# A change to a kernel

A Trainium2 kernel in Tile for eight cores. Each change is traced through the code before it is run; then its result is given, and at the end why.

## The inputs

From the reference program:

~~~python
D_MODEL = 1024
BATCH = 1
SEQ = 1024
DEPTH = 1
MEM_LEN = 256
CONV_CH = D_MODEL
CONV_K = 31
DIFF_HEADS = D_MODEL // 128
DIFF_HEAD_DIM = 64
DIFF_V_DIM = 2 * DIFF_HEAD_DIM
DIFF_WIDTH = DIFF_HEADS * DIFF_V_DIM
X_HEADS = 4
X_HEAD_DIM = D_MODEL // X_HEADS
X_WIDTH = X_HEADS * X_HEAD_DIM
N_BRANCH = 3
Q_BLOCK = 128
IN_SIZES = (
    2 * CONV_CH,
    CONV_CH,
    DIFF_WIDTH,
    DIFF_WIDTH,
    DIFF_WIDTH,
    DIFF_WIDTH,
    X_WIDTH,
    X_WIDTH,
    N_BRANCH * D_MODEL,
)
IN_COLS = sum(IN_SIZES)
IN_SPLITS = tuple(int(c) for c in np.cumsum(IN_SIZES)[:-1])
kernel_name = "hybrid_conformer_diffattn_memxattn_gated"
_drawn_inputs = setup_float32
def setup_float32(seed: int = 0) -> dict:
    key = jax.random.key(0)
    ks = jax.random.split(key, 24)
    f32 = jnp.float32
    L, D = DEPTH, D_MODEL
    def nrm(k, shape, scale):
        return jax.random.normal(k, shape, f32) * scale
    def gain(k, shape):
        return 1.0 + 0.05 * jax.random.normal(k, shape, f32)
    return {
        "x": jax.random.normal(ks[0], (BATCH, SEQ, D), f32),
        "mem": jax.random.normal(ks[1], (BATCH, MEM_LEN, D), f32),
        "norm_g": gain(ks[2], (L, D)),
        "mem_norm_g": gain(ks[3], (L, D)),
        "w_in": nrm(ks[4], (L, D, IN_COLS), D ** -0.5),
        "conv_dw": nrm(ks[5], (L, CONV_K, CONV_CH), CONV_K ** -0.5),
        "conv_dw_b": nrm(ks[6], (L, CONV_CH), 0.02),
        "conv_ln_g": gain(ks[7], (L, CONV_CH)),
        "conv_ln_b": nrm(ks[8], (L, CONV_CH), 0.02),
        "w_conv_proj": nrm(ks[9], (L, CONV_CH, D), CONV_CH ** -0.5),
        "diff_qn_g": gain(ks[10], (L, DIFF_HEAD_DIM)),
        "diff_kn_g": gain(ks[11], (L, DIFF_HEAD_DIM)),
        "lambda_q1": nrm(ks[12], (L, DIFF_HEAD_DIM), 0.1),
        "lambda_k1": nrm(ks[13], (L, DIFF_HEAD_DIM), 0.1),
        "lambda_q2": nrm(ks[14], (L, DIFF_HEAD_DIM), 0.1),
        "lambda_k2": nrm(ks[15], (L, DIFF_HEAD_DIM), 0.1),
        "diff_subln_g": gain(ks[16], (L, DIFF_V_DIM)),
        "w_diff_proj": nrm(ks[17], (L, DIFF_WIDTH, D), DIFF_WIDTH ** -0.5),
        "w_mem_kv": nrm(ks[18], (L, D, 2 * X_WIDTH), D ** -0.5),
        "x_qn_g": gain(ks[19], (L, X_HEAD_DIM)),
        "x_kn_g": gain(ks[20], (L, X_HEAD_DIM)),
        "w_x_proj": nrm(ks[21], (L, X_WIDTH, D), X_WIDTH ** -0.5),
        "w_out": nrm(ks[22], (L, D, D), D ** -0.5),
    }
def setup_float32(seed=0):
    import zlib
    import numpy as np
    out = dict(_drawn_inputs(seed))
    spreads = {}
    factors = {'mem_norm_g': 8.0,
     'conv_dw_b': 7.5,
     'conv_ln_g': 15.86,
     'conv_ln_b': 41.654,
     'diff_qn_g': 4.55,
     'diff_kn_g': 4.884,
     'lambda_q1': 3.276,
     'lambda_q2': 200.0,
     'diff_subln_g': 13.503,
     'x_qn_g': 8.0,
     'x_kn_g': 8.0}
    for name, (base, spread) in spreads.items():
        noise = np.random.default_rng([zlib.crc32(name.encode()), seed]).standard_normal(out[name].shape)
        drawn = base * np.exp(spread * noise) if base else spread * noise
        out[name] = __import__('jax').numpy.asarray(drawn.astype(out[name].dtype))
    for name, factor in factors.items():
        out[name] = (out[name] * factor).astype(out[name].dtype)
    return out
def setup_inputs():
    return {k: jnp.asarray(v).astype(jnp.bfloat16) for k, v in setup_float32(0).items()}
~~~

## The kernel

This version passes the check below.

~~~python
import numpy as np
import concourse.bass as bass
from concourse import mybir
BF = mybir.dt.bfloat16
F32 = mybir.dt.float32
H16 = mybir.dt.float16
AF = mybir.ActivationFunctionType
OP = mybir.AluOpType
AX = mybir.AxisListType
G8 = ("core_a", "core_b", "hbm")
GROUPS = [list(range(8))]
SET_N = "natural_log_exp_and_others"
SET_S = "silu_and_others"
def input_shard_spec():
    return {
        "conv_dw": (None, None, G8),
        "conv_dw_b": (None, G8),
    }
def kernel(tc, ins, outs):
    nc = tc.nc
    out = outs[0]
    ds = bass.ds
    slopes = nc.inline_tensor(
        np.repeat((2.0 ** -np.arange(1, 9)).astype(np.float32)[:, None], 128, 1), name="slopes"
    )
    with (
        tc.sbuf_pool(name="persist", bufs=1) as P,
        tc.sbuf_pool(name="work", bufs=2) as W,
        tc.psum_pool(name="psum", bufs=1) as PS,
        tc.manual_schedule(),
    ):
        def mm(dt=F32):
            return PS.tile([128, 512] if dt == F32 else [128, 1024], dt, name="mm", tag="mm", bufs=3)
        def big(dt=F32):
            return PS.tile([128, 1024] if dt == F32 else [128, 2048], dt, name="s", tag="s", bufs=2)
        pid = nc.sync.partition_id()
        hoff = (pid // 2) * 256
        c128 = pid * 128
        pe_half = nc.tensor.partition_id() % 2
        hT = P.tile([128, 2, 8, 8, 64], H16, name="hT", tag="hT")
        cin = P.tile([128, 8, 2, 128], BF, name="cin")
        xin = P.tile([128, 8, 2, 64], BF, name="xin")
        din = P.tile([128, 8, 128], BF, name="din")
        xo = P.tile([128, 1024], BF, name="xo")
        xrows = ins["x"][0].rearrange("(h t) f -> h t f", h=2)
        for h in range(2):
            nc.sync.dma_start(out=xo[64 * h:64 * h + 64], in_=xrows[h, ds(pid * 64, 64)])
        memn = P.tile([128, 2, 1024], BF, name="memn", tag="e4", bufs=2)
        nc.sync.dma_start(out=memn[:], in_=ins["mem"][0].rearrange("(b p) f -> p b f", p=128))
        win = ins["w_in"][0].rearrange("(k p) c -> p k c", p=128)
        wkv = ins["w_mem_kv"][0].rearrange("(k p) c -> p k c", p=128)
        def load_w(name, src, width=128):
            t = P.tile([128, 8, width], BF, name=name, tag=f"w{width}", bufs=7 if width == 128 else 3)
            nc.sync.dma_start(out=t[:], in_=src)
            return t
        wxk = load_w("wxk", wkv[:, :, ds(hoff, 256)], 256)
        wxv = load_w("wxv", wkv[:, :, ds(1024 + hoff, 256)], 256)
        wb = load_w("wb", win[:, :, ds(1024 + c128, 128)])
        slope = P.tile([128, 1], F32, name="slope")
        nc.sync.dma_start(out=slope[:], in_=slopes[ds(pid, 1), :].rearrange("a p -> p a"))
        ident = P.tile([128, 128], BF, name="ident")
        nc.gpsimd.memset(ident[:], 1.0)
        nc.gpsimd.affine_select(out=ident[:], in_=ident[:], compare_op=OP.is_equal, fill=0.0, base=0,
                                pattern=[[-1, 128]], channel_multiplier=1)
        idh = P.tile([128, 128], H16, name="idh")
        nc.gpsimd.tensor_copy(idh[:], ident[:])
        eps6 = P.tile([128, 1], F32, name="eps6")
        nc.gpsimd.memset(eps6[:], 1e-6)
        eps5 = P.tile([128, 1], F32, name="eps5")
        nc.gpsimd.memset(eps5[:], 1e-5)
        vec = P.tile([128, 72], F32, name="vec")
        cols = {}
        def col(key):
            return vec[:, cols[key][0]:cols[key][0] + cols[key][1]]
        def vrows(specs, base):
            n = sum(k for _, _, k, _ in specs)
            t = P.tile([n, 128], BF, name=f"vr{base}")
            r0 = 0
            for eng, key, k, srcs in specs:
                w = 128 // len(srcs)
                for j, src in enumerate(srcs):
                    eng.dma_start(out=t[r0:r0 + k, w * j:w * j + w], in_=src)
                cols[key] = (base + r0, k)
                r0 += k
            return t, n
        def vk(key):
            return [ins[key][0].rearrange("(k p) -> k p", p=128)]
        vrA, nA = vrows([(nc.scalar, "norm_g", 8, vk("norm_g")), (nc.scalar, "mem_norm_g", 8, vk("mem_norm_g")),
                         (nc.scalar, "x_kn_g", 2, vk("x_kn_g"))], 0)
        nc.scalar.preload_act_table_set(SET_N)
        vrB, nB = vrows([(nc.scalar, "conv_dw", 31, [ins["conv_dw"][0]]), (nc.scalar, "conv_dw_b", 1, vk("conv_dw_b")),
                         (nc.gpsimd, "conv_ln_g", 8, vk("conv_ln_g")), (nc.gpsimd, "conv_ln_b", 8, vk("conv_ln_b")),
                         (nc.gpsimd, "x_qn_g", 2, vk("x_qn_g")), (nc.gpsimd, "diff_subln_g", 1, vk("diff_subln_g")),
                         (nc.gpsimd, "diff_qn_g", 1, [ins["diff_qn_g"][:]] * 2),
                         (nc.gpsimd, "diff_kn_g", 1, [ins["diff_kn_g"][:]] * 2)], nA)
        o256 = P.tile([128, 128], BF, name="o256")
        nc.gpsimd.memset(o256[:], 1.0 / 256)
        ng, mg, xkg = col("norm_g"), col("mem_norm_g"), col("x_kn_g")
        def rstd(dst, src, scale, eps):
            nc.scalar.activation(dst, src, AF.Ln, bias=eps[:], scale=scale)
            nc.scalar.activation(dst, dst, AF.Exp, scale=-0.5)
        with tc.collective(
            replica_groups=GROUPS,
            shared_outs=[hT[:], cin[:], xin[:], din[:]],
            sems=6,
            stream="main",
        ) as cc:
            sems = list(cc.sems)
            def bcast(dst, src, cc=cc, sems=sems, **pat):
                s = sems.pop(0)
                inc = cc.remote_dma_broadcast_einops(dst, src, remote_sem=s, **pat)
                cc.wait_inc(s, inc, acquire=[dst])
            pv = mm(BF)
            nc.tensor.transpose(pv[:, 0:nA], vrA[:], ident[0:nA, 0:nA])
            nc.vector.tensor_copy(vec[:, 0:nA], pv[:, 0:nA])
            junk = P.tile([128, 1024], BF, name="junk", tag="vn")
            ss = P.tile([128, 1], F32, name="ss")
            xh = P.tile([128, 1024], H16, name="xh", tag="xh")
            hs = P.tile([128, 2, 8, 64], H16, name="hs")
            nc.vector.tensor_tensor_reduce(junk[:], xo[:], xo[:], 1.0, 0.0, OP.mult, OP.add, ss[:])
            rstd(ss[:], ss[:], 1.0 / 1024, eps6)
            nc.vector.tensor_scalar(xh[:], xo[:], ss[:], None, OP.mult)
            ph = mm(H16)
            for k in range(8):
                nc.tensor.transpose(ph[:, k * 128:(k + 1) * 128], xh[:, k * 128:(k + 1) * 128], idh[:])
            phv = ph[:].rearrange("p (k h t) -> p k h t", k=8, h=2)
            for h in range(2):
                nc.vector.tensor_tensor(hs[:, h], phv[:, :, h], ng.unsqueeze(2).broadcast_to([128, 8, 64]), OP.mult)
                bcast(hT[:, h], hs[:, h], repeat="R p k t -> S p R k t")
            hown = P.tile([128, 8, 2, 64], H16, name="hown")
            for h in range(2):
                nc.gpsimd.tensor_copy(hown[:, :, h], hs[:, h])
            hown = hown[:].rearrange("p k h t -> p k (h t)")
            wa = P.tile([128, 8, 128], BF, name="wa", tag="w128", bufs=7)
            nc.vector.memset(wa[:, 0, 0:1], 0.0)
            nc.sync.dma_start(out=wa[:], in_=win[:, :, ds(c128, 128)])
            wcg = load_w("wcg", win[:, :, ds(2048 + c128, 128)])
            wdg = load_w("wdg", win[:, :, ds(6144 + c128, 128)])
            wxg = load_w("wxg", win[:, :, ds(8192 + hoff, 256)], 256)
            wq = load_w("wq", win[:, :, ds(3072 + c128, 128)])
            wk = load_w("wk", win[:, :, ds(4096 + c128, 128)])
            wv = load_w("wv", win[:, :, ds(5120 + c128, 128)])
            wxq = load_w("wxq", win[:, :, ds(7168 + hoff, 256)], 256)
            def load_big(src, n):
                t = P.tile([128, 8, 512], BF, name="wbig", tag="wbig", bufs=6)
                nc.sync.dma_start(out=t[:], in_=src[:, :, n * 512:(n + 1) * 512])
                return t
            wm = [[load_big(win[:, :, 9216 + 1024 * i:10240 + 1024 * i], n) for n in range(2)] for i in range(3)]
            wp = {(key, n): load_big(ins[key][0].rearrange("(k p) c -> p k c", p=128), n)
                  for key in ("w_x_proj", "w_conv_proj", "w_diff_proj", "w_out") for n in range(2)}
            mh = P.tile([128, 2, 1024], H16, name="mh", tag="e4", bufs=2)
            mT = P.tile([128, 8, 256], H16, name="mT", tag="e4", bufs=2)
            mss = P.tile([128, 2], F32, name="mss")
            junk2 = P.tile([128, 1024], BF, name="junk2", tag="kT")
            for b in range(2):
                nc.scalar.activation(junk2[:], memn[:, b], AF.Square, accum_out=mss[:, b:b + 1])
            rstd(mss[:], mss[:], 1.0 / 1024, eps6)
            pm = big(H16)
            for b in range(2):
                nc.vector.tensor_scalar(mh[:, b], memn[:, b], mss[:, b:b + 1], None, OP.mult)
            for k in range(8):
                for b in range(2):
                    nc.tensor.transpose(pm[:, k * 256 + b * 128:k * 256 + (b + 1) * 128],
                                        mh[:, b, k * 128:(k + 1) * 128], idh[:])
            for k in range(8):
                src = pm[:, k * 256:(k + 1) * 256]
                if k % 2:
                    nc.vector.tensor_scalar(mT[:, k], src, mg[:, k:k + 1], None, OP.mult)
                else:
                    nc.scalar.activation(mT[:, k], src, AF.Copy, scale=mg[:, k:k + 1])
            def norm256(pss, n, gcol, dst):
                pn = mm()
                for d in range(2):
                    sq = W.tile([128, 512], BF, name="sq")
                    nc.scalar.activation(sq[:, :n], pss[d], AF.Square)
                    nc.tensor.matmul(pn[:, :n], lhsT=o256[:], rhs=sq[:, :n], start=d == 0, stop=d == 1)
                rr = W.tile([128, 512], F32, name="rr")
                rstd(rr[:, :n], pn[:, :n], 1.0, eps6)
                for d in range(2):
                    nc.vector.scalar_tensor_tensor(dst[:, d], pss[d], gcol[:, d:d + 1], rr[:, :n], OP.mult, OP.mult)
            xkT = P.tile([128, 2, 256], H16, name="xkT")
            xvn = P.tile([128, 2, 256], BF, name="xvn")
            xkr = W.tile([128, 512], F32, name="xkr", tag="sb")
            def mem_k():
                pk = mm()
                for d in range(2):
                    for k in range(8):
                        nc.tensor.matmul(pk[:, d * 256:(d + 1) * 256], lhsT=wxk[:, k, d * 128:(d + 1) * 128],
                                         rhs=mT[:, k], start=k == 0, stop=k == 7)
                nc.vector.tensor_copy(xkr[:], pk[:])
            def mem_v():
                pvv = mm()
                for b in range(2):
                    for k in range(8):
                        nc.tensor.matmul(pvv[:, b * 256:(b + 1) * 256], lhsT=mT[:, k, b * 128:(b + 1) * 128],
                                         rhs=wxv[:, k], start=k == 0, stop=k == 7)
                nc.vector.tensor_copy(xvn[:].rearrange("p a b -> p (a b)"), pvv[:])
            pv2 = mm(BF)
            nc.tensor.transpose(pv2[:, 0:nB], vrB[:], ident[0:nB, 0:nB])
            nc.vector.tensor_copy(vec[:, nA:nA + nB], pv2[:, 0:nB])
            cb, lng, lnb, kg = col("conv_dw_b"), col("conv_ln_g"), col("conv_ln_b"), col("diff_kn_g")
            xqg = P.tile([128, 2], F32, name="xqg")
            sg, qg = P.tile([128, 1], F32, name="sg"), P.tile([128, 1], F32, name="qg")
            dwb = P.tile([128, 31], F32, name="dwb")
            nc.vector.tensor_scalar(dwb[:], col("conv_dw"), 0.5, None, OP.mult)
            nc.vector.tensor_scalar(qg[:], col("diff_qn_g"), -0.125, None, OP.mult)
            nc.vector.tensor_scalar(xqg[:], col("x_qn_g"), 1.0 / 16, None, OP.mult)
            nc.vector.tensor_scalar(sg[:], col("diff_subln_g"), 0.8, None, OP.mult)
            u = P.tile([128, 30 + 1024], BF, name="u")
            nc.gpsimd.memset(u[:, 0:30], 0.0)
            bo = P.tile([128, 128], BF, name="bo")
            nc.gpsimd.memset(bo[:], 0.0)
            nc.gpsimd.memset(bo[0:64, 0:64], 1.0 / 64)
            nc.gpsimd.memset(bo[64:128, 64:128], 1.0 / 64)
            o128 = P.tile([128, 128], BF, name="o128")
            nc.gpsimd.memset(o128[:], 1.0 / 128)
            o1k = P.tile([128, 128], BF, name="o1k")
            nc.gpsimd.memset(o1k[:], 1.0 / 1024)
            qz = P.tile([128, 2, 1024], H16, name="qz", tag="qz")
            nc.gpsimd.memset(qz[64:128, 0], 0.0)
            nc.gpsimd.memset(qz[0:64, 1], 0.0)
            lam4 = P.tile([128, 4, 64], BF, name="lam4")
            for i, nm in enumerate(("lambda_q1", "lambda_k1", "lambda_q2", "lambda_k2")):
                nc.gpsimd.dma_start(out=lam4[:, i], in_=ins[nm][0].partition_broadcast(128))
            diagw = P.tile([128, 31, 128], BF, name="diagw")
            for k in range(31):
                nc.gpsimd.tensor_scalar(diagw[:, k], ident[:], dwb[:, k:k + 1], 1.0, OP.mult, OP.mult)
            biasT = P.tile([128, 1024], F32, name="biasT")
            nc.gpsimd.iota(biasT[:], pattern=[[-1, 1024]], base=896, channel_multiplier=1,
                           allow_small_or_imprecise_dtypes=True)
            nc.gpsimd.tensor_scalar(biasT[:], biasT[:], slope[:], 0.0, OP.mult, OP.add)
            nc.gpsimd.affine_select(out=biasT[:], in_=biasT[:], compare_op=OP.is_ge, fill=1e30, base=896,
                                    pattern=[[-1, 1024]], channel_multiplier=1)
            def proj(w, h, ps):
                for k in range(8):
                    nc.tensor.matmul(ps, lhsT=w[:, k], rhs=hT[:, h, :, k, :], start=k == 0, stop=k == 7)
                return ps
            nc.scalar.preload_act_table_set(SET_S)
            cpk = P.tile([128, 8, 2, 128], BF, name="cpk")
            cpv = cpk[:].rearrange("p s c (h t) -> p s c h t", h=2)
            dgs = P.tile([128, 1024], BF, name="dgs")
            xgs = P.tile([128, 2, 512], BF, name="xgs")
            ths = []
            for h in range(2):
                ps = proj(wb, h, mm()[:])
                th = W.tile([128, 512], BF, name="th", tag="g", bufs=2)
                nc.scalar.activation(th[:], ps, AF.Tanh, scale=0.5)
                ths.append(th)
                (mem_k, mem_v)[h]()
            for h in range(2):
                ps = proj(wa, h, mm()[:])
                nc.vector.scalar_tensor_tensor(u[:, 30 + h * 512:30 + (h + 1) * 512], ths[h][:], 1.0, ps, OP.add, OP.mult)
            for h in range(2):
                ps = proj(wcg, h, mm()[:])
                nc.scalar.activation(cpv[:, :, 1, h, :], ps.rearrange("p (s t) -> p s t", s=8), AF.Silu)
            for h in range(2):
                ps = proj(wdg, h, mm()[:])
                nc.scalar.activation(dgs[:, h * 512:(h + 1) * 512], ps, AF.Silu)
            def xproj(w, d, ps):
                for k in range(8):
                    nc.tensor.matmul(ps, lhsT=w[:, k, d * 128:(d + 1) * 128],
                                     rhs=hT[:, ds(pe_half, 1), :, k, :].rearrange("p a r t -> p (a r) t"),
                                     start=k == 0, stop=k == 7)
                return ps
            for d in range(2):
                ps = xproj(wxg, d, mm()[:])
                nc.scalar.activation(xgs[:, d], ps, AF.Silu)
            nc.scalar.preload_act_table_set(SET_N)
            lj = P.tile([128, 64], F32, name="lj")
            ld = P.tile([128, 2], F32, name="ld")
            for i in range(2):
                nc.vector.tensor_tensor_reduce(lj[:], lam4[:, 2 * i], lam4[:, 2 * i + 1], 1.0, 0.0, OP.mult, OP.add,
                                               ld[:, i:i + 1])
            nc.scalar.activation(ld[:], ld[:], AF.Exp)
            nlam = P.tile([128, 1], F32, name="nlam")
            nc.vector.tensor_tensor(nlam[:], ld[:, 1:2], ld[:, 0:1], OP.subtract)
            nc.vector.tensor_scalar(nlam[:], nlam[:], -0.2, None, OP.add)
            kT = P.tile([128, 1024], H16, name="kT", tag="kT")
            vn = P.tile([128, 8, 128], BF, name="vn", tag="vn")
            sqs = {}
            def qk_a(w, h, ps):
                proj(w, h, ps)
                sq = W.tile([128, 512], BF, name="sq")
                nc.scalar.activation(sq[:], ps, AF.Square)
                return sq
            def qk_b(isq, h, ps, sq):
                sl = slice(h * 512, (h + 1) * 512)
                pn = PS.tile([128, 512], F32, name="po", tag="po", bufs=1)
                nc.tensor.matmul(pn[:], lhsT=bo[:], rhs=sq[:], start=True, stop=True)
                rr = W.tile([128, 512], F32, name="rr")
                rstd(rr[:], pn[:], 1.0, eps6)
                if isq:
                    for m in range(2):
                        p = slice(64 * m, 64 * m + 64)
                        nc.vector.scalar_tensor_tensor(qz[p, m, sl], ps[p, :], qg[p, :], rr[p, :], OP.mult, OP.mult)
                else:
                    nc.vector.scalar_tensor_tensor(kT[:, sl], ps, kg, rr[:], OP.mult, OP.mult)
            def v_a(hv):
                ps = proj(wv, hv, mm()[:])
                vt = W.tile([128, 512], BF, name="sq")
                nc.scalar.activation(vt[:], ps, AF.Copy)
                return vt
            def v_b(hv, vt):
                pt = mm(BF)
                for b in range(4):
                    nc.tensor.transpose(pt[:, b * 128:(b + 1) * 128], vt[:, b * 128:(b + 1) * 128], ident[:])
                nc.vector.tensor_copy(vn[:, 4 * hv:4 * hv + 4].rearrange("p a b -> p (a b)"), pt[:, 0:512])
            todo = [(wq, True, 0, lambda: big()[:, 0:512]), (wk, False, 0, lambda: big()[:, 0:512]),
                    (wq, True, 1, lambda: mm()[:]), (wk, False, 1, lambda: mm()[:])]
            prev = None
            for w, isq, h, alloc in todo:
                ps = alloc()
                sq = qk_a(w, h, ps)
                if prev:
                    qk_b(*prev)
                prev = (isq, h, ps, sq)
            vt0 = v_a(0)
            qk_b(*prev)
            vt1 = v_a(1)
            v_b(0, vt0)
            convp = {}
            def conv_part(h, k0, k1):
                if k0 == 0:
                    convp[h] = mm()
                ps = convp[h]
                for k in range(k0, k1):
                    nc.tensor.matmul(ps[:], lhsT=diagw[:, k], rhs=u[:, h * 512 + k:h * 512 + k + 512],
                                     start=k == 0, stop=k == 30)
                if k1 == 31:
                    nc.scalar.activation(cpv[:, :, 0, h, :], ps[:].rearrange("p (s t) -> p s t", s=8),
                                         AF.Identity, bias=cb)
                    if h == 1:
                        bcast(cin[:], cpk[:], rearrange="R p S c t -> S p R c t")
            xqT = P.tile([128, 2, 512], H16, name="xqT")
            xqp = {}
            def xq_part(d):
                xqp[d] = xproj(wxq, d, mm()[:])
                if d == 1:
                    norm256([xqp[0], xqp[1]], 512, xqg, xqT)
            xact = P.tile([128, 8, 2, 64], BF, name="xact")
            pT = P.tile([128, 2, 512], BF, name="pT", tag="pT")
            mst = {}
            def mem_S(b2):
                ps = mm()
                mx = W.tile([128, 2], F32, name="mx")
                l = W.tile([128, 2], F32, name="l")
                r = W.tile([128, 2], F32, name="r")
                pe = W.tile([128, 2, 256], BF, name="pe")
                pd = W.tile([128, 2, 128], BF, name="pd")
                for bb in range(2):
                    b = 2 * b2 + bb
                    for d in range(2):
                        nc.tensor.matmul(ps[:, bb * 256:(bb + 1) * 256], lhsT=xqT[:, d, b * 128:(b + 1) * 128],
                                         rhs=xkT[:, d], start=d == 0, stop=d == 1)
                nc.vector.tensor_reduce(mx[:], ps[:].rearrange("p (a b) -> p a b", a=2), AX.X, OP.max, negate=True)
                for bb in range(2):
                    nc.scalar.activation(pe[:, bb], ps[:, bb * 256:(bb + 1) * 256], AF.Exp,
                                         bias=mx[:, bb:bb + 1], accum_out=l[:, bb:bb + 1])
                nc.vector.reciprocal(r[:], l[:])
                for bb in range(2):
                    nc.vector.tensor_scalar(pd[:, bb], ident[:], r[:, bb:bb + 1], None, OP.mult)
                mst[b2] = (pe, pd)
            def mem_P(b2):
                pe, pd = mst[b2]
                pt = mm()
                for bb in range(2):
                    for kb in range(2):
                        nc.tensor.matmul(pt[:, kb * 256 + bb * 128:kb * 256 + (bb + 1) * 128],
                                         lhsT=pe[:, bb, kb * 128:(kb + 1) * 128], rhs=pd[:, bb],
                                         start=True, stop=True)
                nc.scalar.activation(pT[:, :, b2 * 256:(b2 + 1) * 256],
                                     pt[:].rearrange("p (a b) -> p a b", a=2), AF.Copy)
            def mem_V():
                for d in range(2):
                    ps = mm()
                    for kb in range(2):
                        nc.tensor.matmul(ps[:], lhsT=xvn[:, kb, d * 128:(d + 1) * 128], rhs=pT[:, kb],
                                         start=kb == 0, stop=kb == 1)
                    nc.vector.tensor_tensor(xact[:, :, d, :], ps[:].rearrange("p (s t) -> p s t", s=8),
                                            xgs[:, d].rearrange("p (s t) -> p s t", s=8), OP.mult)
                bcast(xin[:], xact[:], rearrange="R p S d t -> S p R d t")
            mraw = P.tile([128, 3, 1024], BF, name="mraw")
            def merge(i, n, on_act):
                ps = mm()
                for k in range(8):
                    nc.tensor.matmul(ps[:], lhsT=hown[:, k], rhs=wm[i][n][:, k], start=k == 0, stop=k == 7)
                dst = mraw[:, i, n * 512:(n + 1) * 512]
                if on_act:
                    nc.scalar.activation(dst, ps[:], AF.Copy)
                else:
                    nc.vector.tensor_copy(dst, ps[:])
            c1 = P.tile([128, 8, 128], F32, name="c1", tag="e4", bufs=2)
            cq = P.tile([128, 8, 128], BF, name="cq", tag="xh")
            lst = P.tile([128, 3, 128], F32, name="lst")
            def ln_a():
                nc.scalar.activation(cq[:], cin[:, :, 0], AF.Square)
            def ln_b():
                ps = mm()
                for r in range(8):
                    nc.tensor.matmul(ps[:, 0:128], lhsT=o1k[:], rhs=cin[:, r, 0], start=r == 0, stop=r == 7)
                for r in range(8):
                    nc.tensor.matmul(ps[:, 128:256], lhsT=o1k[:], rhs=cq[:, r], start=r == 0, stop=r == 7)
                nc.vector.tensor_copy(lst[:, 0], ps[:, 0:128])
                nc.vector.tensor_tensor(lst[:, 1], lst[:, 0], lst[:, 0], OP.mult)
                nc.vector.tensor_tensor(lst[:, 1], ps[:, 128:256], lst[:, 1], OP.subtract)
                nc.vector.tensor_scalar(lst[:, 1], lst[:, 1], 0.0, None, OP.max)
                rstd(lst[:, 1], lst[:, 1], 1.0, eps5)
                g = nc.gpsimd
                g.tensor_tensor(c1[:], cin[:, :, 0], lst[:, 0:1].broadcast_to([128, 8, 128]), OP.subtract)
                g.tensor_tensor(c1[:], c1[:], lst[:, 1:2].broadcast_to([128, 8, 128]), OP.mult)
                g.tensor_tensor(c1[:], c1[:], lng.unsqueeze(2).broadcast_to([128, 8, 128]), OP.mult)
                g.tensor_tensor(c1[:], c1[:], lnb.unsqueeze(2).broadcast_to([128, 8, 128]), OP.add)
            oT = P.tile([128, 1024], BF, name="oT")
            dact = P.tile([128, 8, 2, 64], BF, name="dact")
            ops_ = [None]
            st = {}
            def att_S(i):
                nk = 128 * (i + 1)
                pss = []
                for m in range(2):
                    ps = big()
                    for c in range(0, nk, 512):
                        n = min(512, nk - c)
                        nc.tensor.matmul(ps[:, c:c + n], lhsT=qz[:, m, i * 128:(i + 1) * 128], rhs=kT[:, c:c + n],
                                         start=True, stop=True)
                    pss.append(ps)
                st[i] = [pss]
            def att_X(i):
                nk = 128 * (i + 1)
                mn = W.tile([128, 2], F32, name="mn")
                l = W.tile([128, 2], F32, name="al")
                pm = []
                for m in range(2):
                    ps = st[i][0][m]
                    sb = W.tile([128, 1024], F32, name="sb", tag="sb")
                    nc.vector.tensor_tensor_reduce(sb[:, :nk], ps[:, :nk], biasT[:, 1024 - nk:], 1.0, 3e38,
                                                   OP.add, OP.min, mn[:, m:m + 1])
                    pb = W.tile([128, 1024], BF, name=f"pb{m}")
                    nc.scalar.activation(pb[:, :nk], sb[:, :nk], AF.Exp, scale=-1.0, bias=mn[:, m:m + 1],
                                         accum_out=l[:, m:m + 1])
                    pm.append(pb)
                st[i] = [pm, l]
            def att_B(i):
                nk = 128 * (i + 1)
                pm, l = st[i]
                r = W.tile([128, 2], F32, name="ar")
                nc.vector.reciprocal(r[:], l[:])
                nc.vector.tensor_tensor(r[:, 1:2], r[:, 1:2], nlam[:], OP.mult)
                a = W.tile([128, 1024], BF, name="t2")
                nc.vector.tensor_scalar(a[:, :nk], pm[1][:, :nk], r[:, 1:2], None, OP.mult)
                nc.vector.scalar_tensor_tensor(a[:, :nk], pm[0][:, :nk], r[:, 0:1], a[:, :nk], OP.mult, OP.add)
                st[i].append(a)
            def att_C(i):
                a = st[i][2]
                pt = mm(BF)
                for j in range(i + 1):
                    nc.tensor.transpose(pt[:, j * 128:(j + 1) * 128], a[:, j * 128:(j + 1) * 128], ident[:])
                aT = W.tile([128, 8, 128], BF, name="aT")
                nc.scalar.activation(aT[:, :i + 1], pt[:, :128 * (i + 1)].rearrange("p (j q) -> p j q", q=128), AF.Copy)
                st[i].append(aT)
            def att_D(i):
                aT = st[i][3]
                if i % 4 == 0:
                    ops_[0] = PS.tile([128, 512], F32, name="po", tag="po", bufs=1)
                po = ops_[0]
                for j in range(i + 1):
                    nc.tensor.matmul(po[:, (i % 4) * 128:(i % 4 + 1) * 128], lhsT=vn[:, j], rhs=aT[:, j],
                                     start=j == 0, stop=j == i)
            def att_N(h):
                sl = slice(h * 512, (h + 1) * 512)
                po = ops_[0]
                sq = W.tile([128, 512], BF, name="sq")
                nc.scalar.activation(sq[:], po[:], AF.Square)
                pn = mm()
                nc.tensor.matmul(pn[:], lhsT=o128[:], rhs=sq[:], start=True, stop=True)
                rr = W.tile([128, 512], F32, name="rr")
                rstd(rr[:], pn[:], 1.0, eps6)
                nc.vector.scalar_tensor_tensor(oT[:, sl], po[:], sg[:], rr[:], OP.mult, OP.mult)
                nc.vector.tensor_tensor(dact[:, :, h, :], oT[:, sl].rearrange("p (s t) -> p s t", s=8),
                                        dgs[:, sl].rearrange("p (s t) -> p s t", s=8), OP.mult)
                if h == 1:
                    bcast(din[:], dact[:].rearrange("p s h t -> p s (h t)"), rearrange="R p S t -> S p R t")
            cact = P.tile([128, 8, 128], BF, name="cact")
            xiv = P.tile([128, 8, 128], BF, name="xiv", tag="pT")
            acts = {"w_conv_proj": cact, "w_x_proj": xiv, "w_diff_proj": din}
            pps = {}
            def x_gather():
                for h in range(2):
                    nc.gpsimd.tensor_copy(
                        xiv[:].rearrange("p (j d) (h t) -> p j d h t", d=2, h=2)[:, :, :, h],
                        xin[:].rearrange("p (j h) d t -> p j h d t", h=2)[:, :, h])
            def pproj(key, n):
                ps = big()[:, 0:512] if key == "w_x_proj" else mm()[:]
                for k in range(8):
                    nc.tensor.matmul(ps, lhsT=acts[key][:, k], rhs=wp[key, n][:, k], start=k == 0, stop=k == 7)
                pps[key, n] = ps
            L = lambda f, *a: (lambda: f(*a))
            fill = {
                (0, 0): [L(v_b, 1, vt1), L(norm256, [xkr[:, 0:256], xkr[:, 256:512]], 256, xkg, xkT), L(xq_part, 0), L(xq_part, 1)], (0, 1): [],
                (1, 0): [L(merge, 0, 0, True)], (1, 1): [L(merge, 0, 1, False)],
                (2, 0): [L(conv_part, 0, 0, 8), L(mem_S, 0)], (2, 1): [L(conv_part, 0, 8, 16), L(mem_S, 1)],
                (3, 0): [L(conv_part, 0, 16, 24), L(mem_P, 0)], (3, 1): [L(conv_part, 0, 24, 31), L(mem_P, 1)],
                (4, 0): [L(conv_part, 1, 0, 8), mem_V], (4, 1): [L(conv_part, 1, 8, 16)],
                (5, 0): [L(conv_part, 1, 16, 24)], (5, 1): [L(conv_part, 1, 24, 31)],
                (6, 0): [L(merge, 1, 0, True)], (6, 1): [L(merge, 1, 1, False), ln_a],
                (7, 0): [L(merge, 2, 0, True), ln_b], (7, 1): [L(merge, 2, 1, False)],
                (8, 0): [x_gather, L(pproj, "w_x_proj", 0)], (8, 1): [L(pproj, "w_x_proj", 1)],
            }
            for i in range(9):
                if i < 8:
                    att_S(i)
                if i > 0:
                    att_B(i - 1)
                if i < 8:
                    att_X(i)
                for f in fill[i, 0]:
                    f()
                if i > 0:
                    att_C(i - 1)
                for f in fill[i, 1]:
                    f()
                if i > 0:
                    att_D(i - 1)
                if i in (4, 8):
                    att_N(i // 4 - 1)
            nc.scalar.preload_act_table_set(SET_S)
            nc.scalar.activation(c1[:], c1[:], AF.Silu)
            nc.vector.tensor_tensor(cact[:], c1[:], cin[:, :, 1], OP.mult)
            for i in (2, 0, 1):
                nc.scalar.activation(mraw[:, i], mraw[:, i], AF.Tanh, scale=0.5)
            ya = P.tile([128, 2, 512], F32, name="ya", tag="e4", bufs=2)
            yt = W.tile([128, 2, 512], F32, name="yt", tag="sb")
            yb = P.tile([128, 1024], BF, name="yb", tag="kT")
            def combine(key, mi, n):
                sl = slice(n * 512, (n + 1) * 512)
                first = key == "w_x_proj"
                dst = ya[:, n] if first else yt[:, n]
                nc.vector.scalar_tensor_tensor(dst, mraw[:, mi, sl], 1.0, pps[key, n], OP.add, OP.mult)
                if key == "w_conv_proj":
                    nc.vector.tensor_tensor(ya[:, n], ya[:, n], yt[:, n], OP.add)
                elif key == "w_diff_proj":
                    nc.vector.tensor_tensor(yb[:, sl], ya[:, n], yt[:, n], OP.add)
            for key, mi in (("w_x_proj", 2), ("w_conv_proj", 0), ("w_diff_proj", 1)):
                for n in range(2):
                    if key != "w_x_proj":
                        pproj(key, n)
                    combine(key, mi, n)
        yT = P.tile([128, 8, 128], BF, name="yT", tag="qz")
        for n in range(2):
            pt = mm(BF)
            for j in range(4):
                k = 4 * n + j
                nc.tensor.transpose(pt[:, j * 128:(j + 1) * 128], yb[:, k * 128:(k + 1) * 128], ident[:])
            nc.scalar.activation(yT[:, 4 * n:4 * n + 4], pt[:, 0:512].rearrange("p (j q) -> p j q", q=128), AF.Copy)
        oact = P.tile([128, 2, 512], BF, name="oact", tag="vn")
        oall = P.tile([128, 2, 8, 512], BF, name="oall", tag="hT")
        outv = out[0].rearrange("(h r t) f -> h t r f", h=2, r=8)
        with tc.collective(replica_groups=GROUPS, shared_outs=[oall[:]], sems=2, stream="outs") as cc2:
            sems2 = list(cc2.sems)
            for n in range(2):
                ps = mm()
                for k in range(8):
                    nc.tensor.matmul(ps[:], lhsT=yT[:, k], rhs=wp["w_out", n][:, k], start=k == 0, stop=k == 7)
                nc.vector.scalar_tensor_tensor(oact[:, n], ps[:], 0.5, xo[:, n * 512:(n + 1) * 512], OP.mult, OP.add)
                bcast(oall[:, n], oact[:, n], cc2, sems2, repeat="R p f -> S p R f")
                for h in range(2):
                    nc.sync.dma_start(out=outv[h, :, :, n * 512:(n + 1) * 512], in_=oall[64 * h:64 * h + 64, n])
~~~

## The check

Each version is built for the chip and then run in the instruction-level simulator with its race detector on. The run must end, and the outputs must be finite and agree with the reference within bounds. A version can fail by a data race, a semaphore race, a deadlock, NaN or inf, wrong values, a read of memory that it has not written, or a refusal by the build. The simulator fills memory that was never written with NaN and refuses most reads of bytes that still belong to an earlier tile. Tile gives a tile its slot at its first write; tiles of one tag take their slots in the order in which the code first writes them, while other ready work may be reordered; a deadlock over slots is found when the kernel is built. The race detector takes semaphore waits and drains, with what follows from them, as order. Queue order serves between TensorE's matmuls and transposes, except in the row-tile case below; on another engine it does not order a compute instruction's write after an earlier compute instruction's read, whatever the distance. It also counts as data races, when nothing orders them, two engines on one PSUM bank and 32-partition quadrant, reads included; two matmuls from different row tiles of one tiling mode into one bank and quadrant; and two Pool instructions in which different Q7 cores both read or both write the same 16 partitions, the cores being counted from each operand's start partition. A wait on an engine's compute instruction covers its earlier compute instructions. Most reads of SBUF or PSUM bytes last written under another tensor's name are refused, padding included.

## Change 1, to the kernel above

~~~diff
--- before.py
+++ after.py
@@ -50,7 +50,7 @@
         win = ins["w_in"][0].rearrange("(k p) c -> p k c", p=128)
         wkv = ins["w_mem_kv"][0].rearrange("(k p) c -> p k c", p=128)
         def load_w(name, src, width=128):
-            t = P.tile([128, 8, width], BF, name=name, tag=f"w{width}", bufs=7 if width == 128 else 3)
+            t = P.tile([128, 8, width], BF, name=name, tag=f"w{width}", bufs=7 if width == 128 else 4)
             nc.sync.dma_start(out=t[:], in_=src)
             return t
         wxk = load_w("wxk", wkv[:, :, ds(hoff, 256)], 256)
@@ -141,13 +141,21 @@
             wk = load_w("wk", win[:, :, ds(4096 + c128, 128)])
             wv = load_w("wv", win[:, :, ds(5120 + c128, 128)])
             wxq = load_w("wxq", win[:, :, ds(7168 + hoff, 256)], 256)
-            def load_big(src, n):
-                t = P.tile([128, 8, 512], BF, name="wbig", tag="wbig", bufs=6)
+            def load_big(src, n, tag="wbig", bufs=6):
+                t = P.tile([128, 8, 512], BF, name="wbig", tag=tag, bufs=bufs)
                 nc.sync.dma_start(out=t[:], in_=src[:, :, n * 512:(n + 1) * 512])
                 return t
             wm = [[load_big(win[:, :, 9216 + 1024 * i:10240 + 1024 * i], n) for n in range(2)] for i in range(3)]
-            wp = {(key, n): load_big(ins[key][0].rearrange("(k p) c -> p k c", p=128), n)
-                  for key in ("w_x_proj", "w_conv_proj", "w_diff_proj", "w_out") for n in range(2)}
+            wov = ins["w_out"][0].rearrange("(k p) c -> p k c", p=128)
+            wp = {}
+            for key in ("w_x_proj", "w_conv_proj"):
+                for n in range(2):
+                    wp[key, n] = load_big(ins[key][0].rearrange("(k p) c -> p k c", p=128), n)
+            wo = [load_w(f"wo{n}", wov[:, :, n * 256:(n + 1) * 256], 256) for n in range(4)]
+            diagw = P.tile([128, 32, 128], BF, name="diagw", tag="diagw")
+            for n in range(2):
+                wp["w_diff_proj", n] = load_big(ins["w_diff_proj"][0].rearrange("(k p) c -> p k c", p=128), n,
+                                                *((("diagw", 1),) if n == 0 else ((),))[0])
             mh = P.tile([128, 2, 1024], H16, name="mh", tag="e4", bufs=2)
             mT = P.tile([128, 8, 256], H16, name="mT", tag="e4", bufs=2)
             mss = P.tile([128, 2], F32, name="mss")
@@ -222,7 +230,6 @@
             lam4 = P.tile([128, 4, 64], BF, name="lam4")
             for i, nm in enumerate(("lambda_q1", "lambda_k1", "lambda_q2", "lambda_k2")):
                 nc.gpsimd.dma_start(out=lam4[:, i], in_=ins[nm][0].partition_broadcast(128))
-            diagw = P.tile([128, 31, 128], BF, name="diagw")
             for k in range(31):
                 nc.gpsimd.tensor_scalar(diagw[:, k], ident[:], dwb[:, k:k + 1], 1.0, OP.mult, OP.mult)
             biasT = P.tile([128, 1024], F32, name="biasT")
@@ -256,8 +263,8 @@
             for h in range(2):
                 ps = proj(wdg, h, mm()[:])
                 nc.scalar.activation(dgs[:, h * 512:(h + 1) * 512], ps, AF.Silu)
-            def xproj(w, d, ps):
-                for k in range(8):
+            def xproj(w, d, ps, k0=0, k1=8):
+                for k in range(k0, k1):
                     nc.tensor.matmul(ps, lhsT=w[:, k, d * 128:(d + 1) * 128],
                                      rhs=hT[:, ds(pe_half, 1), :, k, :].rearrange("p a r t -> p (a r) t"),
                                      start=k == 0, stop=k == 7)
@@ -379,11 +386,17 @@
                     nc.vector.tensor_tensor(xact[:, :, d, :], ps[:].rearrange("p (s t) -> p s t", s=8),
                                             xgs[:, d].rearrange("p (s t) -> p s t", s=8), OP.mult)
                 bcast(xin[:], xact[:], rearrange="R p S d t -> S p R d t")
+                x_gather()
             mraw = P.tile([128, 3, 1024], BF, name="mraw")
-            def merge(i, n, on_act):
-                ps = mm()
-                for k in range(8):
+            mps = {}
+            def merge(i, n, part, on_act):
+                if part == 0:
+                    mps[i, n] = mm()
+                ps = mps[i, n]
+                for k in range(4 * part, 4 * part + 4):
                     nc.tensor.matmul(ps[:], lhsT=hown[:, k], rhs=wm[i][n][:, k], start=k == 0, stop=k == 7)
+                if part == 0:
+                    return
                 dst = mraw[:, i, n * 512:(n + 1) * 512]
                 if on_act:
                     nc.scalar.activation(dst, ps[:], AF.Copy)
@@ -410,7 +423,6 @@
                 g.tensor_tensor(c1[:], c1[:], lst[:, 1:2].broadcast_to([128, 8, 128]), OP.mult)
                 g.tensor_tensor(c1[:], c1[:], lng.unsqueeze(2).broadcast_to([128, 8, 128]), OP.mult)
                 g.tensor_tensor(c1[:], c1[:], lnb.unsqueeze(2).broadcast_to([128, 8, 128]), OP.add)
-            oT = P.tile([128, 1024], BF, name="oT")
             dact = P.tile([128, 8, 2, 64], BF, name="dact")
             ops_ = [None]
             st = {}
@@ -475,8 +487,9 @@
                 nc.tensor.matmul(pn[:], lhsT=o128[:], rhs=sq[:], start=True, stop=True)
                 rr = W.tile([128, 512], F32, name="rr")
                 rstd(rr[:], pn[:], 1.0, eps6)
-                nc.vector.scalar_tensor_tensor(oT[:, sl], po[:], sg[:], rr[:], OP.mult, OP.mult)
-                nc.vector.tensor_tensor(dact[:, :, h, :], oT[:, sl].rearrange("p (s t) -> p s t", s=8),
+                oT = W.tile([128, 512], BF, name="oT", tag="g", bufs=2)
+                nc.vector.scalar_tensor_tensor(oT[:], po[:], sg[:], rr[:], OP.mult, OP.mult)
+                nc.vector.tensor_tensor(dact[:, :, h, :], oT[:].rearrange("p (s t) -> p s t", s=8),
                                         dgs[:, sl].rearrange("p (s t) -> p s t", s=8), OP.mult)
                 if h == 1:
                     bcast(din[:], dact[:].rearrange("p s h t -> p s (h t)"), rearrange="R p S t -> S p R t")
@@ -495,17 +508,23 @@
                     nc.tensor.matmul(ps, lhsT=acts[key][:, k], rhs=wp[key, n][:, k], start=k == 0, stop=k == 7)
                 pps[key, n] = ps
             L = lambda f, *a: (lambda: f(*a))
-            fill = {
-                (0, 0): [L(v_b, 1, vt1), L(norm256, [xkr[:, 0:256], xkr[:, 256:512]], 256, xkg, xkT), L(xq_part, 0), L(xq_part, 1)], (0, 1): [],
-                (1, 0): [L(merge, 0, 0, True)], (1, 1): [L(merge, 0, 1, False)],
-                (2, 0): [L(conv_part, 0, 0, 8), L(mem_S, 0)], (2, 1): [L(conv_part, 0, 8, 16), L(mem_S, 1)],
-                (3, 0): [L(conv_part, 0, 16, 24), L(mem_P, 0)], (3, 1): [L(conv_part, 0, 24, 31), L(mem_P, 1)],
-                (4, 0): [L(conv_part, 1, 0, 8), mem_V], (4, 1): [L(conv_part, 1, 8, 16)],
-                (5, 0): [L(conv_part, 1, 16, 24)], (5, 1): [L(conv_part, 1, 24, 31)],
-                (6, 0): [L(merge, 1, 0, True)], (6, 1): [L(merge, 1, 1, False), ln_a],
-                (7, 0): [L(merge, 2, 0, True), ln_b], (7, 1): [L(merge, 2, 1, False)],
-                (8, 0): [x_gather, L(pproj, "w_x_proj", 0)], (8, 1): [L(pproj, "w_x_proj", 1)],
-            }
+            v_b(1, vt1)
+            norm256([xkr[:, 0:256], xkr[:, 256:512]], 256, xkg, xkT)
+            conv_cuts = [0, 4, 8, 12, 16, 20, 24, 28, 31]
+            def conv_q(h, j0, j1):
+                return [L(conv_part, h, conv_cuts[j], conv_cuts[j + 1]) for j in range(j0, j1)]
+            def merge_q(i, n, on_act):
+                return [L(merge, i, n, part, on_act) for part in range(2)]
+            queue = [L(xq_part, 0), L(xq_part, 1)] + conv_q(0, 0, 8)
+            queue += [L(mem_S, 0)] + conv_q(1, 0, 2) + [L(mem_S, 1)] + conv_q(1, 2, 5)
+            queue += [L(mem_P, 0), L(mem_P, 1)] + conv_q(1, 5, 8) + [mem_V]
+            queue += merge_q(0, 0, True) + merge_q(0, 1, False) + [ln_a] + merge_q(1, 0, True) + [ln_b]
+            queue += merge_q(1, 1, False) + merge_q(2, 0, True) + merge_q(2, 1, False)
+            budget = [(2, 0), (2, 2), (2, 2), (2, 2), (2, 2), (3, 2), (3, 2), (3, 2), (2, 1)]
+            def take(n):
+                for _ in range(n):
+                    if queue:
+                        queue.pop(0)()
             for i in range(9):
                 if i < 8:
                     att_S(i)
@@ -513,16 +532,18 @@
                     att_B(i - 1)
                 if i < 8:
                     att_X(i)
-                for f in fill[i, 0]:
-                    f()
+                take(budget[i][0])
                 if i > 0:
                     att_C(i - 1)
-                for f in fill[i, 1]:
-                    f()
+                take(budget[i][1])
                 if i > 0:
                     att_D(i - 1)
-                if i in (4, 8):
-                    att_N(i // 4 - 1)
+                if i == 4:
+                    att_N(0)
+            att_N(1)
+            take(len(queue))
+            pproj("w_x_proj", 0)
+            pproj("w_x_proj", 1)
             nc.scalar.preload_act_table_set(SET_S)
             nc.scalar.activation(c1[:], c1[:], AF.Silu)
             nc.vector.tensor_tensor(cact[:], c1[:], cin[:, :, 1], OP.mult)
@@ -552,16 +573,17 @@
                 k = 4 * n + j
                 nc.tensor.transpose(pt[:, j * 128:(j + 1) * 128], yb[:, k * 128:(k + 1) * 128], ident[:])
             nc.scalar.activation(yT[:, 4 * n:4 * n + 4], pt[:, 0:512].rearrange("p (j q) -> p j q", q=128), AF.Copy)
-        oact = P.tile([128, 2, 512], BF, name="oact", tag="vn")
-        oall = P.tile([128, 2, 8, 512], BF, name="oall", tag="hT")
+        oact = P.tile([128, 4, 256], BF, name="oact", tag="vn")
+        oall = P.tile([128, 4, 8, 256], BF, name="oall", tag="hT")
         outv = out[0].rearrange("(h r t) f -> h t r f", h=2, r=8)
-        with tc.collective(replica_groups=GROUPS, shared_outs=[oall[:]], sems=2, stream="outs") as cc2:
+        with tc.collective(replica_groups=GROUPS, shared_outs=[oall[:]], sems=4, stream="outs") as cc2:
             sems2 = list(cc2.sems)
-            for n in range(2):
+            for n in range(4):
                 ps = mm()
                 for k in range(8):
-                    nc.tensor.matmul(ps[:], lhsT=yT[:, k], rhs=wp["w_out", n][:, k], start=k == 0, stop=k == 7)
-                nc.vector.scalar_tensor_tensor(oact[:, n], ps[:], 0.5, xo[:, n * 512:(n + 1) * 512], OP.mult, OP.add)
+                    nc.tensor.matmul(ps[:, 0:256], lhsT=yT[:, k], rhs=wo[n][:, k], start=k == 0, stop=k == 7)
+                nc.vector.scalar_tensor_tensor(oact[:, n], ps[:, 0:256], 0.5, xo[:, n * 256:(n + 1) * 256],
+                                               OP.mult, OP.add)
                 bcast(oall[:, n], oact[:, n], cc2, sems2, repeat="R p f -> S p R f")
                 for h in range(2):
-                    nc.sync.dma_start(out=outv[h, :, :, n * 512:(n + 1) * 512], in_=oall[64 * h:64 * h + 64, n])
+                    nc.sync.dma_start(out=outv[h, :, :, n * 256:(n + 1) * 256], in_=oall[64 * h:64 * h + 64, n])
~~~

### Trace

1. The diff in order.
- `load_w`: tag `w256` goes from 3 to 4 slots of 8·256·2 = 4096 bytes.
- `load_big` gains `tag` and `bufs`. `wo[0..3]` are four 256-wide `w_out` tiles in `w256`. `diagw` becomes [128, 32, 128] under tag `diagw`, with its `tile()` call moved up. `w_diff_proj` half 0 goes into that tag with one slot; half 1 stays in `wbig`.
- The old `diagw` tile line goes; its 31 Pool writes stay.
- `xproj` gains `k0, k1`. `mem_V` now ends with `x_gather()`. `merge` splits into two parts over one PSUM tile.
- `oT` moves from P to W under tag `g`, 512 wide.
- The `fill` table becomes a queue with a budget. `att_N(1)`, the rest of the queue and both `w_x_proj` products follow the loop.
- The output runs in four column quarters with four semaphores.

2. `w256`: first writes in code order are `wxk`, `wxv`, `wxg`, `wxq`, then `wo0..wo3`. Slot reuse makes `wo0` wait for the `mem_k` matmuls, `wo1` for `mem_v`, `wo2` for `xproj(wxg, ...)`, `wo3` for `xq_part`. Does any of those readers need a `wo` tile? None does: `wo` is read only in the final loop. By itself this tag has no cycle.

3. `wbig`: six slots. First writes are six `wm` halves, `w_x_proj` 0 and 1, `w_conv_proj` 0 and 1, then `w_diff_proj` 1. That is eleven tiles; five need the release of `wm[0][0]`, `wm[0][1]`, `wm[1][0]`, `wm[1][1]`, `wm[2][0]`. Each is released by the second part of a merge, and no merge reads any `wp` tile, so this tag alone drains.

4. The star expression: for n = 0, `(("diagw", 1),)[0]` is `("diagw", 1)`; for n = 1, `((),)[0]` is `()`. Both calls are well formed. Slot bytes: `diagw` is 32·128·2 = 8192, and the weight tile is 8·512·2 = 8192, so the two fit the same slot.

5. Who first gets the single `diagw` slot? The lines in code order are:
- `diagw = P.tile([128, 32, 128], BF, name="diagw", tag="diagw")`, which writes nothing;
- `load_big(ins["w_diff_proj"]..., n, "diagw", 1)`, whose `nc.sync.dma_start(out=t[:], ...)` is a write;
- much later, `nc.gpsimd.tensor_scalar(diagw[:, k], ident[:], dwb[:, k:k + 1], ...)`, for k = 0, 1, ..., 30.
A tile takes its slot at its first write, and the tag's first writes follow code order. So the weight tile holds the slot first, and `diagw` must wait for that tile's release. Does an earlier line write even one element of `diagw`, as `nc.vector.memset(wa[:, 0, 0:1], 0.0)` does for `wa`? No line between the tile call and the load writes it.

6. When is the weight tile released? Its only reader is `pproj("w_diff_proj", 0)`, eight matmuls with `rhs=wp[key, n][:, k]`, in the combine loop at the end. On TensorE those come after every `conv_part`. `conv_part(0, 0, 4)` has `lhsT=diagw[:, k]`, so it waits for the Pool writes of `diagw[:, 0]` onward, and those wait for the slot. The Trainium skill's TensorE page has matmuls start and complete in program order, with only weight loads pulled ahead. With `tc.manual_schedule()` in force, the late matmuls cannot overtake the blocked convolution ones when the kernel is built either.

7. Could data flow alone break that chain if the order on TensorE were relaxed? `pproj("w_diff_proj", 0)` needs `din`, which `att_N(1)` broadcasts; attention does not itself need `diagw`. But `tc.manual_schedule()` is in force and the code issues `conv_part` from trip i = 1, before `att_N(1)`. `budget[0]` is (2, 0): trip 0 pops the two `xq_part` entries. Trip 1, budget (2, 2), pops `conv_part` 0:4, 4:8, 8:12 and 12:16. The blocked matmuls therefore sit ahead of nearly all of attention.

8. A second closure of the same loop: on the sync queue the `w_diff_proj` 0 load follows `w_x_proj` 0, which needs `merge(0, 0, ...)` finished. All merges stand in `queue` after every `conv_q` entry. So even the load that must precede `diagw` waits, in issued order, for merges behind the convolution, which needs `diagw`. The cycle is: load behind merge, merge behind `conv_part`, `conv_part` behind `diagw`, `diagw` behind the load's tile.

9. Remaining places. The queue length is 2 + 8 + 1 + 2 + 1 + 3 + 2 + 3 + 1 + 4 + 1 + 2 + 1 + 2 + 2 + 2 = 37; the budget takes 2 + 16 + 15 + 3 = 36, and `take(len(queue))` runs the last, `merge(2, 1, 1)`, before its `mraw` half is read. Every part is issued.

10. `conv_cuts` covers 0..31 in eight pieces, with `start` at k = 0 and `stop` at k = 30. Each accumulation holds its own `mm` tile of one bank, so transposes and `mem_S` landing between pieces take other banks and leave its written-bits alone. The merge halves run k = 0..3 and 4..7 on one tile likewise.

11. `x_gather` in `mem_V` reads `xin` after the broadcast's `wait_inc(..., acquire=[dst])`. Its `xiv` shares tag `pT`, first written after `pT`'s last readers in the same `mem_V`. That order is sound.

12. `oT` in tag `g` follows the two `th` tiles, which are read into `u` long before, so the slots come free. The output takes four `sems.pop` calls against `sems=4`, 256 columns each in a one-bank PSUM tile, and `oall` is 4·8·256·2 = 16384 bytes as before. Nothing there stops.

13. Weighing: one finding, and it holds on every schedule that keeps the stated first-write order. The early `w_diff_proj` load claims the only `diagw` slot, and its release lies behind matmuls that need `diagw`. A slot cycle of this kind is met when the kernel is built, before values or races can matter. The forecast is a deadlock.

Verdict before the run: it deadlocks (chance of passing: 4 in 100).

### Result

The version deadlocked.

~~~text
concourse.bass_interp.DeadlockException: Deadlock detected!
Tile wbig_215 (needed by I-216, InstDMACopy from kernel.py::146) is waiting for a slot of tag 'wbig' (without tag= or offset=, a tile's tag is its name) of pool 'persist' (bufs=6); all of that tag's slots are held by wbig_203, wbig_205, wbig_207, wbig_209, wbig_211, wbig_213.
If the tiles on a line above must be live at the same time, raise bufs= for their tag or give some of them another tag.
Core 0, ins I-218, InstDMACopy from kernel.py::146 deadlocked waiting for instruction I-216, InstDMACopy from kernel.py::146 to start in instruction I-218
Core 0, ins I-220, InstDMACopy from kernel.py::146 deadlocked waiting for instruction I-218, InstDMACopy from kernel.py::146 to start in instruction I-220
Core 0, ins I-224, InstDMACopy from kernel.py::54 deadlocked waiting for instruction I-222, InstDMACopy from kernel.py::146 to start in instruction I-224
Core 0, ins I-226, InstDMACopy from kernel.py::54 deadlocked waiting for instruction I-224, InstDMACopy from kernel.py::54 to start in instruction I-226
Core 0, ins I-228, InstDMACopy from kernel.py::54 deadlocked waiting for instruction I-226, InstDMACopy from kernel.py::54 to start in instruction I-228
Core 0, ins I-233, InstDMACopy from kernel.py::146 deadlocked waiting for instruction I-230, InstDMACopy from kernel.py::54 to start in instruction I-233
Core 0, ins I-235, InstDMACopy from kernel.py::146 deadlocked waiting for instruction I-222, InstDMACopy from kernels/tile_own_5a4c661d3
~~~

## Trying a fix

Steps 5 and 8 found this fault. wbig_215 is the "w_x_proj" 0 tile; the six holders are the wm halves, released only by merges behind conv_part. The early "w_diff_proj" 0 load must follow diagw's first Pool write; the message is cut at its end.

~~~diff
--- before.py
+++ after.py
@@ -154,7 +154,6 @@
             wo = [load_w(f"wo{n}", wov[:, :, n * 256:(n + 1) * 256], 256) for n in range(4)]
             diagw = P.tile([128, 32, 128], BF, name="diagw", tag="diagw")
-            for n in range(2):
-                wp["w_diff_proj", n] = load_big(ins["w_diff_proj"][0].rearrange("(k p) c -> p k c", p=128), n,
-                                                *((("diagw", 1),) if n == 0 else ((),))[0])
+            wdv = ins["w_diff_proj"][0].rearrange("(k p) c -> p k c", p=128)
+            wp["w_diff_proj", 1] = load_big(wdv, 1)
             mh = P.tile([128, 2, 1024], H16, name="mh", tag="e4", bufs=2)
             mT = P.tile([128, 8, 256], H16, name="mT", tag="e4", bufs=2)
@@ -233,4 +232,5 @@
             for k in range(31):
                 nc.gpsimd.tensor_scalar(diagw[:, k], ident[:], dwb[:, k:k + 1], 1.0, OP.mult, OP.mult)
+            wp["w_diff_proj", 0] = load_big(wdv, 0, "diagw", 1)
             biasT = P.tile([128, 1024], F32, name="biasT")
             nc.gpsimd.iota(biasT[:], pattern=[[-1, 1024]], base=896, channel_multiplier=1,
~~~

diagw now takes its slot first, so the convolution and then the merges can run. The moved load waits for the last conv_part, ahead of its only reader, and no other input load stands behind it on the sync queue. No bytes are added to a nearly full SBUF. The risk left is a fault in the queue or the four-part output that the deadlock hid; their slot orders and counts recount cleanly, so a pass is likely. Chance of passing: 82 in 100.

The patched version passed the check.

The pass confirms that putting the first write of `diagw` ahead of the `"w_diff_proj"` 0 load cures the deadlock, and that no second fault lay behind it for the check; the patched version was not run on a chip. The shared slot, the queue and the four output parts stay. Half 0 is now issued behind half 1, so it also waits for `merge(2, 0, 1, True)`: an earlier start is given up, and issuing half 0 first would avoid that.

## Why change 1 failed

The rule is that tiles of one tag take its slots in the code order of their first writes, and a DMA write counts as one; the position of the `tile()` call does not. It comes from the stated slot rule of Tile. Before the change `diagw` had a tag of its own, so no weight load could take its slot ahead of its Pool writes, and `merge(0, ...)` preceded `conv_part`.

On a chip. The build stops while the instructions are being ordered, so no program exists and nothing reaches a chip.

The trace in hindsight. Step 5 decided the case and holds, since the order of first writes gives `w_diff_proj` 0 the slot before `diagw`; step 8 holds too and gives the loop whose load end the message shows. Step 6's loop, over the release, was not reached, because the load had not started. The queue's 37 entries against a budget of 36, and the 8192 bytes for each tile of tag `diagw`, recount as the trace has them. The patched version keeps the code of steps 2 and 9 to 12, and its pass settles their doubts for the simulator only. The `diagw` link rests on the printed code, because the printed message does not name it.

To carry over. When a change puts a late weight load into the one-slot tag of an early tile, compare the code order of their first writes, not of the `tile()` calls. Then follow the load's DMA queue and its last reader for a path back to that early tile.
